# A change to a kernel

A Trainium2 kernel in raw Bass. Each change is traced through the code before it is run; then its result is given, and at the end why.

## The inputs

From the reference program:

~~~python
D_MODEL = 1024
BATCH = 1
SEQ = 512
DEPTH = 2
EPS = 1e-6
MLSTM_HEADS = 4
MLSTM_HEAD_DIM = 128
MLSTM_WIDTH = MLSTM_HEADS * MLSTM_HEAD_DIM
MLSTM_CHUNK = 128
CONV_GROUPS = 4
CONV_CH = D_MODEL // 2
CONV_K = 3
IN0_WIDTH = 4 * MLSTM_WIDTH + 2 * MLSTM_HEADS + 3 * CONV_CH
MIX0_WIDTH = MLSTM_WIDTH + CONV_CH
SB_HEADS = 16
SB_HEAD_DIM = D_MODEL // SB_HEADS
SB_BLOCK = 128
PEER_HEADS = 8
PEER_NKEYS = 128
PEER_EXPERTS = PEER_NKEYS * PEER_NKEYS
PEER_QDIM = 256
PEER_HALF = PEER_QDIM // 2
PEER_TOPK = 16
PEER_TOKEN_BLOCK = 128
kernel_name = "hybrid_mlstm_conv_stickbreak_peer"
_drawn_inputs = setup_inputs
def setup_inputs(seed: int = 0) -> dict:
    key = jax.random.key(seed)
    ks = iter(jax.random.split(key, 40))
    nrm = lambda shape, s: jax.random.normal(next(ks), shape, jnp.float32) * s
    gain = lambda n: 1.0 + 0.02 * jax.random.normal(next(ks), (n,), jnp.float32)
    D = D_MODEL
    inp = {}
    inp["x"] = nrm((BATCH, SEQ, D), 1.0)
    inp["c"] = nrm((BATCH, D), 1.0)
    inp["l0_ada_w"] = nrm((D, 6 * D), 0.2 * D ** -0.5)
    inp["l0_ada_b"] = nrm((6 * D,), 0.01)
    inp["l0_norm_mix"] = gain(D)
    inp["l0_w_in"] = nrm((D, IN0_WIDTH), D ** -0.5)
    inp["l0_b_igate"] = nrm((MLSTM_HEADS,), 0.5)
    inp["l0_b_fgate"] = jnp.linspace(3.0, 6.0, MLSTM_HEADS, dtype=jnp.float32) + nrm((MLSTM_HEADS,), 0.1)
    inp["l0_conv_w"] = nrm((CONV_K, CONV_CH), CONV_K ** -0.5)
    inp["l0_mlstm_norm"] = gain(MLSTM_WIDTH)
    inp["l0_w_out"] = nrm((MIX0_WIDTH, D), MIX0_WIDTH ** -0.5)
    inp["l0_norm_ffn"] = gain(D)
    inp["l0_peer_wq"] = nrm((D, PEER_HEADS * PEER_QDIM), D ** -0.5)
    inp["l0_peer_k1"] = nrm((PEER_NKEYS, PEER_HALF), PEER_HALF ** -0.5)
    inp["l0_peer_k2"] = nrm((PEER_NKEYS, PEER_HALF), PEER_HALF ** -0.5)
    inp["l0_peer_u"] = nrm((PEER_EXPERTS, D), D ** -0.5)
    inp["l0_peer_v"] = nrm((PEER_EXPERTS, D), PEER_HEADS ** -0.5)
    inp["l1_ada_w"] = nrm((D, 6 * D), 0.2 * D ** -0.5)
    inp["l1_ada_b"] = nrm((6 * D,), 0.01)
    inp["l1_norm_mix"] = gain(D)
    inp["l1_w_qkv"] = nrm((D, 3 * D), D ** -0.5)
    inp["l1_q_norm"] = gain(SB_HEAD_DIM)
    inp["l1_k_norm"] = gain(SB_HEAD_DIM)
    inp["l1_w_out"] = nrm((D, D), D ** -0.5)
    inp["l1_norm_ffn"] = gain(D)
    inp["l1_peer_wq"] = nrm((D, PEER_HEADS * PEER_QDIM), D ** -0.5)
    inp["l1_peer_k1"] = nrm((PEER_NKEYS, PEER_HALF), PEER_HALF ** -0.5)
    inp["l1_peer_k2"] = nrm((PEER_NKEYS, PEER_HALF), PEER_HALF ** -0.5)
    inp["l1_peer_u"] = nrm((PEER_EXPERTS, D), D ** -0.5)
    inp["l1_peer_v"] = nrm((PEER_EXPERTS, D), PEER_HEADS ** -0.5)
    return inp
def setup_inputs(seed=0):
    import zlib
    import numpy as np
    out = dict(_drawn_inputs(seed))
    spreads = {}
    factors = {'l0_b_igate': 43.312,
     'l0_mlstm_norm': 2.868,
     'l1_ada_b': 2.75,
     'l1_norm_mix': 3.281,
     'l1_q_norm': 6.577,
     'l1_k_norm': 6.454,
     'l1_norm_ffn': 10.156}
    for name, (base, spread) in spreads.items():
        noise = np.random.default_rng([zlib.crc32(name.encode()), seed]).standard_normal(out[name].shape)
        drawn = base * np.exp(spread * noise) if base else spread * noise
        out[name] = __import__('jax').numpy.asarray(drawn.astype(out[name].dtype))
    for name, factor in factors.items():
        out[name] = (out[name] * factor).astype(out[name].dtype)
    return out
~~~

## The kernel

This version passes the check below. Parts that the changes do not touch are left out, as marked.

~~~python
from contextlib import ExitStack
import concourse.bass as bass
from concourse import mybir
F32 = mybir.dt.float32
F32R = mybir.dt.float32r
BF16 = mybir.dt.bfloat16
U32 = mybir.dt.uint32
ALU = mybir.AluOpType
ACT = mybir.ActivationFunctionType
AX_X = mybir.AxisListType.X
ds = bass.ds
P = 128
SEQ = 512
D = 1024
DC = D // P
EPS = 1e-6
CH = SEQ // P
HEADS = 4
SB_HEADS = 16
# ... lines 20 to 25 left out
A_RING = 4
UNIT = 4
U_EARLY = 26
QUAD = 4
# ... lines 30 to 91 left out
RING = 4
# ... lines 93 to 96 left out
    layer = "d" * N_OUT + "a" * N_WQ + dense
    return "a" * N_IN + layer + "a" * N_QKV + layer
COUNTS = {"scores": N_WQ, "sc": N_WQ, "ranked": N_WQ, "gate_arg": 1, "gate_exp": 1, "ex": 3, "ex_tp": 3,
          "exT": 5, "hot": QUADS, "one": QUADS, "one_lo": QUADS, "gate_lo": 1, "g_mm": PAIRS_OF_TOKENS, "g_hi": PAIRS_OF_TOKENS, "g_out": PAIRS_OF_TOKENS, "stored0": 16 * PIECES * ((STORED + 1) // 2), "stored1": 16 * PIECES * (STORED // 2), "picked": 2,
          "h_rows": 1, "u_row": 16 * PICKS // U_ROWS, "v_row": 16 * PICKS // V_ROWS, "dotted": PICKS, "z_gel": 2,
          "added": PICKS, "acc": DENSE_C - 1, "y_rows": 2 * DENSE_C, "turned": DC,
          "gel_stored": 16 * (NKEYS // 4 - 1), "unit0": 16 * NKEYS // UNIT - 16, "unit1": 16 * NKEYS // UNIT, "product": NKEYS, "a_hi": NKEYS,
          "acted": NKEYS}
NORMS = ("n0", "f0", "n1", "f1")
# ... lines 106 to 113 stand in the diff
def normed(tag, name):
    def count(t):
        if t in HALVED:
            return DC + 2 if name in ("sq", "acc") else 2 * NORM_COUNTS[name]
        return NORM_COUNTS[name]
    return sum(count(t) for t in NORMS[:NORMS.index(tag)])
LOW_ROW = 32
# ... lines 121 to 138 stand in the diff
N_ADA = 10 * DC
ADA_SPARE = 4
# ... lines 141 to 147 left out
def build(nc, stream, x_t, c, ada, ada_b, gains, gate_b, conv_w, mnorm, keys, qk_norm, u0, v0, u1, v1, out_t):
# ... lines 149 to 151 left out
    place = [base]
    def sb(name, shape, dt=F32):
        size = mybir.dt.size(dt)
        for n in shape[1:]:
            size *= n
        t = nc.alloc_sbuf_tensor_at(name, shape, dt, offset=place[0])
        place[0] += -(-size // 64) * 64
        assert place[0] <= limit, (name, place[0], limit)
        return t
    ident = sb("ident", [P, P])
# ... lines 162 to 168 stand in the diff
    causal = sb("causal", [P, P])
    rowsel_at = place[0]
# ... lines 171 to 186 left out
    eps = sb("eps", [P, 1])
# ... lines 188 to 197 left out
    arena = place[0]
    place[0] = h_lo_at
    rowsel_f = sb("rowsel_f", [LOW_ROW + HEADS, HEADS, P])
    place[0] = arena
    KB = 1024
    ada_first = sb("ada_first", [P, DC, 2, D])
    place[0] = arena + 64 * KB
    sq = sb("sq", [P, 2, SEQ])
    acc = sb("acc", [P, SEQ])
    hw = sb("hw", [P, DC, SEQ])
    assert place[0] <= limit
    place[0] = arena
# ... lines 210 to 232 left out
    place[0] = arena + 82 * KB
    ada_more = sb("ada_more", [P, 2, D])
    qw, den_w = kT, vT
    place[0] = rrow_at
    num_sq = sb("num_sq", [P, 2, SEQ], F32R)
    ones_r = sb("ones_r", [P, P], F32R)
    place[0] = temp_at
# ... lines 240 to 245 left out
    place[0] = arena
# ... lines 247 to 250 left out
    qf = sb("qf", [P, 2, SEQ])
# ... lines 252 to 266 stand in the diff
    k_lo = sb("k_lo", [P, DC, SEQ], F32R)
    place[0] = hot_at
    qk_hi = sb("qk_hi", [P, 2, 2, SEQ], F32R)
    place[0] = rowsel_at
    negtri_r = sb("negtri_r", [P, P], F32R)
    negones_r = sb("negones_r", [P, P], F32R)
# ... lines 273 to 279 stand in the diff
    place[0] = arena
    pick = sb("pick", [P, TOPK, CH * PH, TOPK])
    place[0] = arena + N_WQ * SEQ * 4
# ... lines 283 to 294 left out
    place[0] = arena + N_WQ * SEQ * 4
# ... lines 296 to 298 left out
    place[0] = ranked_end
    assert place[0] <= limit - 4 * SEQ * 4
    place[0] = arena
# ... lines 302 to 307 left out
    place[0] = max(place[0], ranked_end)
# ... lines 309 to 313 left out
    place[0] = arena
    y_rows = sb("y_rows", [P, DENSE_C, D])
    place[0] = hot_at
    plane = sb("plane", [P, 2, QUAD, 2, NKEYS], F32R)
    gel_at = limit - 4 * DENSE_T * 4 - (limit % 64)
    place[0] = gel_at
    gel = sb("gel", [P, 4, DENSE_T])
    place[0] = arena
    gates = sb("gates", [P, 2, STORED, UNIT, BATCH])
    gin = sb("gin", [P, 2, UNIT, DENSE_T])
    place[0] = arena + 2 * NKEYS * BATCH * 4
# ... lines 325 to 327 left out
    place[0] = h_lo_at
    v_rows = sb("v_rows", [P, V_ROWS, D])
    place[0] = h_hi_at
# ... lines 331 to 334 left out
    banks = ctx.enter_context(nc.psum_tensor("banks", [P, RING, SEQ], F32))
    bank = [banks[:, i, :] for i in range(RING)]
    gbank = [ctx.enter_context(nc.psum_tensor(f"gbank{i}", [P, QUAD, 2, NKEYS], F32)) for i in range(2)]
    misc = [gbank[i // 2][:, 2 * (i % 2):2 * (i % 2) + 2].rearrange("p t n e -> p (t n e)") for i in range(4)]
    keys_at = bank[2][:, 0:NKEYS]
    high_part = bank[2][:, NKEYS:]
    h_rows = gbank[0][:].rearrange("p t n e -> p (t n e)")
    pair_sums = [b.rearrange("p (t n e) -> p t n e", t=PAIR, n=2) for b in (bank[3], misc[2], misc[3])]
    posf = gbank[1][:].rearrange("p (n t) m e -> p n (t m e)", n=2)
    sums = [[misc[2], misc[3]], [bank[2], bank[3]], [bank[0], bank[1]]]
    def square_sums_of(tag):
        return bank[3] if tag == "n1" else misc[0]
    sems = {}
    def S(name):
        if name not in sems:
            sems[name] = ctx.enter_context(nc.semaphore(name))
        return sems[name]
# ... lines 352 to 369 left out
    def _(sp_):
# ... lines 371 to 373 left out
        def load_x(q):
            rows = slice(2 * q, 2 * q + 2)
            sp_.dma_start(xT[:, rows, :], x_t[:, rows, :]).then_inc(S(f"x_landed{q}"), 16)
# ... lines 377 to 379 left out
        sp_.dma_start(cvec[:], c.partition_broadcast(P)).then_inc(S("c_landed"), 16)
# ... lines 381 to 393 left out
        def load_after(t, off=0):
            sp_.wait_ge(split_lo, t - RING + 1 + off)
# ... lines 396 to 405 left out
        def load_unit(layer, u):
            past = counted(layer)
            if u >= 2:
                sp_.wait_ge(S("acted"), past["acted"] + UNIT * (u - 1))
# ... lines 410 to 412 left out
            if u * UNIT >= KEPT:
                if u == 2:
                    for s in range(4):
                        sp_.wait_ge(S(f"gel_stored{s}"), past["gel_stored"] + 16 * (NKEYS // 4 - 1))
                sp_.dma_start(gin[:, u % 2, :, :], gel_dram[layer].rearrange("e p t -> p e t")[
                    :, own, :]).then_inc(S(f"unit{u % 2}"), 16)
        def stack_head(h):
# ... lines 420 to 427 stand in the diff
                for half, x in enumerate(pair):
                    rows = slice(HD * half, HD * half + HD)
                    sp_.dma_start(stacks[h % 2][rows, n, :].bitcast(F32), x[own, :].bitcast(F32)
                                  ).then_inc(S(f"stacked{h % 2}"), 16)
        done = RING
# ... lines 433 to 444 stand in the diff
            for s in range(2):
                sp_.wait_ge(S(f"stored{s}"), past[f"stored{s}"] + 16 * PIECES * ((STORED + 1 - s) // 2))
            for s in range(4):
                sp_.wait_ge(S(f"gel_stored{s}"), past["gel_stored"] + 16 * (2 * UNIT // 4))
# ... lines 449 to 456 left out
        sp_.wait_ge(S("out_stored"), 16 * DC)
    @block.gpsimd
    def _(pool):
        def link(ins, n=[0]):
            n[0] += 1
            ins.then_inc(S("pool_link"), 1)
            pool.wait_ge(S("pool_link"), n[0])
# ... lines 464 to 466 left out
        pool.memset(mean[:], 1.0 / D).then_inc(S("mean_ready"), 1)
# ... lines 468 to 476 left out
        link(pool.affine_select(out=sel, in_=sel, compare_op=ALU.not_equal, fill=1.0, base=0,
                                pattern=[[-1, HEADS], [0, P]], channel_multiplier=1))
# ... lines 479 to 537 left out
        def split_side(m, n):
# ... lines 539 to 541 left out
            x, lo = ((aq, q_lo), (ak, k_lo))[n]
# ... lines 543 to 568 left out
    def _(act):
# ... lines 570 to 576 left out
        def link(ins, n=[0]):
            n[0] += 1
            ins.then_inc(S("act_link"), 1)
            act.wait_ge(S("act_link"), n[0])
        def square(tag, k, x_ready):
            act.wait_ge(*x_ready)
            wait(act, S("norm_acc"), normed(tag, "acc") + k - 1)
            act.activation(sq[:, k % 2, :], xT[:, k, :], ACT.Square).then_inc(S("norm_sq"), 1)
        def ada_load(n):
            b = n % 4
            wait(act, S("ada_used"), n - 3)
            act.dma_start((ada_w, ada_more)[b // 2][:, b % 2, :], ada[2 * DC + n]).then_inc(S(f"ada{b}"), 16)
        def v_ada_load(i):
            act.wait_ge(S("ada_used"), 4 * DC + V_COL + max(i - 1, 0))
            act.dma_start(ada_w[:, i % 2, :], ada[6 * DC + V_COL + i]).then_inc(S(f"ada{i % 2}"), 16)
        def spare_load(tile, col, first, i):
            if i >= ADA_SPARE:
                act.wait_ge(S("ada_used"), 4 * DC + col + i - ADA_SPARE + 1)
            b = (first + i) % ADA_SPARE
# ... lines 596 to 602 stand in the diff
                act.wait_ge(S("const_ready"), 1)
                act.activation(rowsel[:], rowsel_f[:], ACT.Copy)
            if k in (5, 6):
# ... lines 606 to 615 stand in the diff
                               ).then_inc(S("norm_hi"), 1)
        norm("n0")
        ada_load(0)
        ada_load(1)
        def row_log():
# ... lines 621 to 623 left out
            act.activation(t1[:], t1[:], ACT.Ln, bias=1.0).then_inc(S("row_ln"), 1)
        def row_exps():
# ... lines 626 to 633 left out
            act.activation(emrow[:], emrow[:], ACT.Exp, scale=-1.0).then_inc(S("row_exp"), 1)
# ... lines 635 to 638 left out
        def head_work(h, step, beside=None):
            if step == 0:
# ... lines 641 to 644 left out
                act.activation(pt[:], pt[:], ACT.Exp, scale=-1.0).then_inc(S("d_exp"), 1)
            elif step == 2:
                act.wait_ge(S("den"), h + 1)
                act.activation(den_w[:, h, :], misc[1][:], ACT.Abs).then_inc(S("den_abs"), 1)
# ... lines 649 to 652 left out
                if beside is not None:
# ... lines 654 to 660 stand in the diff
        for m in range(N_IN):
# ... lines 662 to 674 left out
            elif which == 0:
                act.activation(qT[:, k, :], b[:], ACT.Copy, scale=float(P) ** -0.5).then_inc(e, 1)
# ... lines 677 to 691 left out
            if m == ADA_FROM - 1:
                act.wait_ge(S("norm_lo"), normed("n0", "lo") + DC)
# ... lines 694 to 708 left out
        def half_square(layer, m, half):
            own, tag = slice(half * HALF, half * HALF + HALF), f"f{layer}"
# ... lines 711 to 713 left out
                act.wait_ge(emptied_sem["d"], emptied("d", OUTP[layer] + m))
# ... lines 715 to 723 stand in the diff
            for k in range(DC):
                act.wait_ge(S("norm_y"), normed(tag, "y") + half * DC + k + 1)
                act.activation(h_hi[:, k, own], hw[:, k, own], ACT.Identity, bias=mod[:, l, part + k:part + k + 1]
                               ).then_inc(S("norm_hi"), 1)
        def projected_out(layer):
            for m in range(N_OUT):
# ... lines 730 to 740 left out
                    high(t + LEAD)
# ... lines 742 to 750 stand in the diff
            half_highs(layer, 0)
            half_root(layer, 1)
# ... lines 753 to 769 left out
            def u_tile(n, off=0, pairs=()):
# ... lines 771 to 776 left out
                act.activation(gel[:, s, :], bank[t % 2][:, 0:DENSE_T], ACT.Gelu).then_inc(emptied_sem["a"], 1)
# ... lines 778 to 786 left out
            first = 16
# ... lines 788 to 803 left out
            def low_planes(q):
# ... lines 805 to 807 left out
                for u in range(QUAD):
                    last = act.activation(plane[:, q % 2, u, 1, :], hot[:, q % 2, 1, u, :].bitcast(F32), ACT.Copy,
                                          scale=gate_lo[:, QUAD * q + u:QUAD * q + u + 1])
# ... lines 811 to 840 left out
            def gelu_rows(n):
                own = slice(n * Z_HALF, Z_HALF if n == 0 else PICKS)
                act.wait_ge(S("dotted"), past["dotted"] + own.stop)
                act.activation(z[:, own], z[:, own], ACT.Gelu).then_inc(S("z_gel"), 1)
            for v in range(NKEYS):
                if v == 0:
# ... lines 847 to 858 stand in the diff
                else:
# ... lines 860 to 863 left out
            if layer == 0:
                for k in range(DC):
                    square("n1", k, (emptied_sem["d"], emptied("d", t0 + 2 * NKEYS - DC + k)))
# ... lines 867 to 873 stand in the diff
        def root(m):
            act.wait_ge(S("qk_ss"), m + 1)
            act.activation(qrs[:], misc[2 + m % 2][:], ACT.Ln, bias=eps[:], scale=1.0 / HD).then_inc(S("qk_ln"), 1)
            act.wait_ge(S("qk_ln"), m + 1)
            act.activation(qrs[:], qrs[:], ACT.Exp, scale=-0.5).then_inc(S("qk_rstd"), 1)
# ... lines 879 to 882 left out
        def sticks(h, groups):
            for g in groups:
# ... lines 885 to 887 left out
                act.activation(zs, zs, ACT.Exp, scale=-1.0).then_inc(S("z_exp"), 1)
                act.wait_ge(S("z_exp"), GROUPS * h + g + 1)
                act.activation(zs, zs, ACT.Ln, bias=1.0).then_inc(S("z_ln"), 1)
        for m in range(N_QKV):
# ... lines 892 to 898 left out
            if m < 2 * DC:
                wait(act, S("qk_done"), m - 1)
# ... lines 901 to 904 left out
            else:
                if m < 2 * DC + 2:
                    act.wait_ge(S("qk_done"), m - 1)
# ... lines 908 to 944 left out
    def _(pe):
        def tile(t, hi, lo, off=0, ready=None, width=SEQ, more=None):
# ... lines 947 to 978 left out
        def v_tile(layer, v):
# ... lines 980 to 986 left out
            hi, lo = w_hi[:, t % RING, :], w_lo[:, t % RING, :]
            for c in range(DENSE_C):
                own = slice(c * P, (c + 1) * P)
                ah, al = a_hi[:, v % A_RING, own], a_lo[:, v % A_RING, own]
                for a, w in ((ah, hi), (al, hi), (ah, lo)):
                    for half in range(2):
                        mm = pe.matmul(sums[c][half][:], a, w[:, half * SEQ:(half + 1) * SEQ],
                                       start=(v == 0 and a is ah and w is hi), stop=(v == NKEYS - 1 and w is lo))
# ... lines 995 to 1000 stand in the diff
            pe.wait_ge(S("added"), past["added"] + PICKS)
            pe.wait_ge(S("y_rows"), past["y_rows"] + 2 * DENSE_C)
            for k in range(DC):
                if k >= 4:
                    pe.wait_ge(emptied_sem["d"], emptied("d", DENSE[layer] + 2 * NKEYS - DC + k - 4))
                own = slice(k * P, (k + 1) * P)
                for c in range(CH):
# ... lines 1008 to 1033 stand in the diff
                pe.wait_ge(emptied_sem[EVAC[t - RING]], emptied(EVAC[t - RING], t - RING))
        def highs(t, k, first):
            w = slice(k * P, (k + 1) * P)
            pe.matmul(bank[t % RING][:], w_hi[:, t % RING, w], h_hi[:, k, :], start=first, stop=False)
            pe.matmul(bank[t % RING][:], w_lo[:, t % RING, w], h_hi[:, k, :], start=False, stop=False)
# ... lines 1039 to 1043 left out
        def ends_and_first(layer):
            tag, ends, t0 = f"f{layer}", OUTP[layer] + N_OUT - 2, WQ[layer]
            def own(half):
                return slice(half * HALF, half * HALF + HALF)
# ... lines 1048 to 1051 left out
            def end_half(t, half):
                for k in range(DC):
                    product(t, k, w_hi, h_hi, half, start=(k == 0))
                    product(t, k, w_hi, h_lo, half)
# ... lines 1056 to 1077 stand in the diff
                    for t in (t0, t0 + 1):
                        product(t, k, w_hi, h_hi, half, start=(k == 0))
                        product(t, k, w_lo, h_hi, half)
            def first_lows(half):
                for t in (t0, t0 + 1):
                    for k in range(DC):
                        if t == t0:
                            pe.wait_ge(S("norm_lo"), normed(tag, "lo") + half * DC + k + 1)
                        last = product(t, k, w_hi, h_lo, half, stop=(k == DC - 1))
                    if half:
                        last.then_inc(tile_done, 1)
            begin(ends)
            end_half(ends, 0)
            begin(ends + 1)
            end_half(ends + 1, 0)
# ... lines 1093 to 1104 stand in the diff
        def first_tiles(tag, t0):
            for t in (t0, t0 + 1):
                begin(t)
                for k in range(DC):
                    if t == t0:
                        pe.wait_ge(S("norm_hi"), normed(tag, "hi") + k + 1)
                    highs(t, k, k == 0)
            for t in (t0, t0 + 1):
                for k in range(DC):
                    if t == t0:
                        pe.wait_ge(S("norm_lo"), normed(tag, "lo") + k + 1)
                    lows(t, k, k == DC - 1)
        def ring_by_rows(t0, ks, by_rows, hi_ready, lo_ready):
# ... lines 1118 to 1126 left out
            for t in range(t0, t0 + RING):
                for k in ks[by_rows:]:
                    if t == t0:
                        hi_ready(k)
                    highs(t, k, False)
                    if t == t0:
# ... lines 1133 to 1139 stand in the diff
                wait(pe, S("hm"), h)
                for k in range(CH - 1):
                    last = pe.transpose(misc[2][:, k * P:(k + 1) * P], kT[:, h, k * P:(k + 1) * P], ident[:])
# ... lines 1143 to 1249 left out
        def peer(layer):
# ... lines 1251 to 1309 left out
            for v in range(NKEYS):
# ... lines 1311 to 1317 stand in the diff
            wait(pe, S("qk_ln"), m - 1)
# ... lines 1319 to 1328 left out
        def logits(h, blocks=(3, 2, 1, 0)):
            q, k_hi, k_lo_ = (stacks[h % 2][:, n, :] for n in range(3))
            pe.wait_ge(S(f"stacked{h % 2}"), STACKED * (h // 2 + 1))
            for j in blocks:
# ... lines 1333 to 1337 left out
                if j == 2:
                    both = [P, 2, P]
                    diag = zgroup(h, 0)[:, 0:2 * P].rearrange("p (j t) -> p j t", j=2)
                    pe.matmul(diag, identb[:], masked[:].unsqueeze(1).to_broadcast(both), start=False, stop=True,
                              skip_group_check=True).then_inc(S("z"), 1)
                elif j < 2:
                    pe.matmul(zq(h, j, j)[:, 0:P], identb[:], masked[:], start=False, stop=True,
                              skip_group_check=True).then_inc(S("z"), 1)
        for m in range(N_QKV):
            if m == 0:
                first_tiles("n1", QKV1)
# ... lines 1349 to 1363 left out
        def log_weights(h):
            pe.wait_ge(S("sp"), GROUPS * (h + 1))
            for n in (3, 2, 1, 0):
                if n != 2:
                    pe.wait_ge(S("sp_hi"), GROUPS * h + GROUP_OF[n] + 1)
                for part_ in (sp_hi, sp_lo):
                    if n != 2 and part_ is sp_lo:
                        pe.wait_ge(S("sp_lo"), GROUPS * h + GROUP_OF[n] + 1)
                    last = pe.matmul(zq(h, n, n), negtri_r[:], part_[:, from_key(n)], start=False, stop=True,
                                     skip_group_check=True)
# ... lines 1374 to 1404 left out
    def _(dve):
        links = [0]
        def link(ins):
            links[0] += 1
            ins.then_inc(S("dve_link"), 1)
            dve.wait_ge(S("dve_link"), links[0])
        def ada_dot(row, dst):
            dve.tensor_tensor_reduce(row, row, cvec[:], 1.0, 0.0, ALU.mult, ALU.add, dst).then_inc(S("ada_used"), 1)
        def v_mod_dot(i):
            dve.wait_ge(S(f"ada{i % 2}"), 16 * (DC + i // 2 + 1))
            ada_dot(ada_w[:, i % 2, :], mod[:, 1, V_COL + i:V_COL + i + 1])
        def spare_dot(tile, col, r):
            b = r % ADA_SPARE
            dve.wait_ge(S(f"ada_part{b}"), 16 * (r // ADA_SPARE + 2))
            dve.tensor_tensor_reduce(tile[:, b, :], tile[:, b, :], cvec[:], 1.0, 0.0, ALU.mult, ALU.add,
                                     mod[:, 1, col:col + 1]).then_inc(S("ada_used"), 1)
# ... lines 1421 to 1425 left out
        def add_square(tag, k):
            dve.wait_ge(S("norm_sq"), normed(tag, "sq") + k + 1)
            if k == 0:
                dve.tensor_copy(acc[:], sq[:, 0, :]).then_inc(S("norm_acc"), 1)
            else:
                dve.wait_ge(S("norm_acc"), normed(tag, "acc") + k)
                dve.tensor_tensor(acc[:], acc[:], sq[:, k % 2, :], ALU.add).then_inc(S("norm_acc"), 1)
        def first_lows(t):
# ... lines 1434 to 1448 stand in the diff
            for k in range(DC):
                dve.scalar_tensor_tensor(out=hw[:, k, :], in0=xT[:, k, :], scalar=scol[:, n, k:k + 1], in1=misc[1][:],
                                         op0=ALU.mult, op1=ALU.mult).then_inc(S("norm_y"), 1)
            for k in range(DC):
                dve.wait_ge(S("norm_y"), normed(tag, "y") + k + 1)
                dve.wait_ge(S("norm_hi"), normed(tag, "hi") + k + 1)
                dve.scalar_tensor_tensor(out=h_lo[:, k, :], in0=hw[:, k, :], scalar=mod[:, l, part + k:part + k + 1],
                                         in1=h_hi[:, k, :].bitcast(F32), op0=ALU.add, op1=ALU.subtract
                                         ).then_inc(S("norm_lo"), 1)
# ... lines 1458 to 1479 left out
        link(dve.scalar_tensor_tensor(out=gain_b[:], in0=adab[:, 0, DC:2 * DC], scalar=1.0, in1=gain[:, 0, :],
                                      op0=ALU.add, op1=ALU.mult))
# ... lines 1482 to 1484 left out
        for t in range(2):
# ... lines 1486 to 1492 stand in the diff
                                     in1=h_hi[:, k, :].bitcast(F32), op0=ALU.add, op1=ALU.subtract
                                     ).then_inc(S("norm_lo"), 1)
        for k in range(DC):
# ... lines 1496 to 1498 left out
            dve.scalar_tensor_tensor(out=hw[:, k, :], in0=xT[:, k, :], scalar=scol[:, 0, k:k + 1], in1=misc[1][:],
                                     op0=ALU.mult, op1=ALU.mult).then_inc(S("norm_y"), 1)
# ... lines 1501 to 1514 left out
        link(dve.scalar_tensor_tensor(out=scanb[:, 0, :, H:], in0=lf[:], scalar=0.0, in1=t1[:],
                                      op0=ALU.min, op1=ALU.subtract))
# ... lines 1517 to 1559 left out
        def head_work(h, step):
            w0, w1, w2, hm = pt[:], qw[:, h, :], den_w[:, h, :], qT[:, h, :]
            if step == 0:
# ... lines 1563 to 1574 left out
                dve.tensor_tensor(by_chunk(w0), by_chunk(w0), causal[:].unsqueeze(1).to_broadcast([P, CH, P]),
                                  ALU.mult).then_inc(S("pt"), 1)
            elif step == 1:
                dve.wait_ge(S("iw_mm"), h + 1)
                dve.tensor_tensor(w1, qT[:, h, :], misc[2][:], ALU.mult).then_inc(S("qw"), 1)
# ... lines 1580 to 1596 left out
            else:
# ... lines 1598 to 1601 left out
                if h == HEADS - 1:
                    for k in range(HEADS):
                        dve.wait_ge(S("conv_hi"), k + 1)
                        dve.tensor_tensor(h_lo[:, HEADS + k, :], chT[:, k, :], h_hi[:, HEADS + k, :].bitcast(F32),
# ... lines 1606 to 1613 stand in the diff
            dve.scalar_tensor_tensor(out=qT[:, h, :], in0=qT[:, h, :], scalar=mnormc[:, h:h + 1],
                                     in1=oT[:, h, :], op0=ALU.mult, op1=ALU.mult).then_inc(S("mix"), 1)
# ... lines 1616 to 1620 left out
        def convolve(k):
# ... lines 1622 to 1629 left out
            dve.tensor_tensor(y, y, cbT[:, k, :], ALU.mult).then_inc(S("conv"), 1)
# ... lines 1631 to 1644 left out
        dve.wait_ge(S("ada_used"), 4 * DC)
# ... lines 1646 to 1661 left out
        def half_add(layer, half):
            own = slice(half * HALF, half * HALF + HALF)
            tag = f"f{layer}"
# ... lines 1665 to 1678 stand in the diff
            for k in range(DC):
                dve.scalar_tensor_tensor(out=hw[:, k, own], in0=xT[:, k, own], scalar=scol[:, 2 * layer + 1, k:k + 1],
                                         in1=misc[1][:, own], op0=ALU.mult, op1=ALU.mult).then_inc(S("norm_y"), 1)
        def half_low(layer, half, k):
            own, tag = slice(half * HALF, half * HALF + HALF), f"f{layer}"
            l, part = SHIFT[tag]
            dve.wait_ge(S("norm_y"), normed(tag, "y") + half * DC + k + 1)
            dve.wait_ge(S("norm_hi"), normed(tag, "hi") + half * DC + k + 1)
            dve.scalar_tensor_tensor(out=h_lo[:, k, own], in0=hw[:, k, own], scalar=mod[:, l, part + k:part + k + 1],
                                     in1=h_hi[:, k, own].bitcast(F32), op0=ALU.add, op1=ALU.subtract
                                     ).then_inc(S("norm_lo"), 1)
        def output(layer):
            for m in range(N_OUT - 2):
# ... lines 1692 to 1694 left out
                if layer == 0 and 3 <= m < N_OUT - 3:
                    for n in (2 * m - 6, 2 * m - 5):
                        spare_dot(ada_out, n, n)
            add_square(f"f{layer}", N_OUT - 3)
            half_update(layer, N_OUT - 2, 0)
# ... lines 1700 to 1719 stand in the diff
                half_low(layer, 1, k)
# ... lines 1721 to 1842 left out
            def product(n, off=0):
# ... lines 1844 to 1854 left out
                dve.tensor_tensor(x[:, REST:], x[:, REST:], stage[:, STORED % 2, (n - KEPT) % NKEYS, :],
                                  ALU.mult).then_inc(S("product"), 1)
            def a_low(n, off=0):
                hi, lo = a_hi[:, n % A_RING, :], a_lo[:, n % A_RING, :]
# ... lines 1859 to 1878 left out
            for v in range(NKEYS):
# ... lines 1880 to 1884 left out
                    dot(dot_beside(v))
# ... lines 1886 to 1893 stand in the diff
                else:
# ... lines 1895 to 1898 left out
            for k in range(DC):
                t = DENSE[layer] + 2 * NKEYS - DC + k
                dve.wait_ge(S("turned"), past["turned"] + k + 1)
                dve.wait_ge(emptied_sem["d"], emptied("d", t) - DC)
# ... lines 1903 to 1916 stand in the diff
            dve.tensor_tensor(qsq_lo[:], qsq[:, m % 2, :], qsq_hi[:, m % 2, :].bitcast(F32),
                              ALU.subtract).then_inc(S("qsq_lo"), 1)
        square_low(0)
        for m in range(2 * DC):
# ... lines 1921 to 1925 left out
            dve.scalar_tensor_tensor(out=(aq, ak)[which][:, k, :], in0=qf[:, m % 2, :],
                                     scalar=qkn[:, which:which + 1], in1=qrs[:], op0=ALU.mult, op1=ALU.mult
# ... lines 1928 to 1934 stand in the diff
        columns(3, 1, 3 * DC)
# ... lines 1936 to 2014 left out
~~~

## The check

Each version is built for the chip and then run in the instruction-level simulator with its race detector on. The run must end, and the outputs must be finite and agree with the reference within bounds. A version can fail by a data race, a semaphore race, a deadlock, NaN or inf, wrong values, a read of memory that it has not written, or a refusal by the build. The simulator fills memory that was never written with NaN and refuses most reads of bytes that still belong to an earlier tile.

## Change 1, to the kernel above

~~~diff
--- before.py
+++ after.py
@@ -106,8 +106,8 @@
 HALVED = ("f0", "f1")
 HALF = SEQ // 2
 HALF_CH = CH // 2
-NORM_COUNTS = {"sq": DC, "acc": DC, "var": 1, "std": 1, "root": 1, "rstd": 1, "y": DC, "hi": DC, "lo": DC}
-BY_VECTOR = {"n0": 0, "n1": DC // 2}
+NORM_COUNTS = {"sq": DC, "acc": DC, "ln": 1, "rstd": 1, "y": DC, "hi": DC, "lo": DC}
+SUMMED_BESIDE = DC // 2
 SHIFT = {"n0": (0, 0), "f0": (0, 3 * DC), "n1": (1, 0), "f1": (1, 3 * DC)}
 def counted(layer):
     return {name: n * layer for name, n in COUNTS.items()}
@@ -121,18 +121,18 @@
 KEY_AT = [sum(SEQ - n * P for n in range(j + 1, CH)) for j in range(CH)]
 KEPT_KEYS = sum(SEQ - n * P for n in range(CH))
 STACKED = 6 * 16
-STACK_FROM = (21, 24)
+STACK_FROM = (21, 24, 27)
 HEAD_AT = (20, 22)
 def dots_of(m):
-    if 2 <= m < 8:
+    if 2 <= m < 14:
         return range(m - 2, m - 1)
-    return range(2 * m - 10, 2 * m - 8) if 8 <= m < 17 else range(0)
+    return range(2 * m - 16, 2 * m - 14) if 14 <= m < 20 else range(0)
 def from_key(j):
     return slice(KEY_AT[j], KEY_AT[j] + SEQ - j * P)
 GROUPS = 3
 GROUP_OF = (2, 1, 0, 0)
 GROUP_KEYS = (slice(0, from_key(2).stop), from_key(1), from_key(0))
-OUT_DOTS, V_DOTS, QKV_DOTS = 6, 18, 24
+OUT_DOTS, V_DOTS, QKV_DOTS = 4, 20, 24
 V_COL = OUT_DOTS
 QKV_COL = V_COL + V_DOTS
 assert QKV_COL + QKV_DOTS == ADA
@@ -162,7 +162,6 @@
     identb = sb("identb", [P, P], BF16)
     ones = sb("ones", [P, P])
     mean = sb("mean", [P, 1])
-    root_mean = sb("root_mean", [P, CH])
     halfones = sb("halfones", [P, P])
     negtri = sb("negtri", [P, P])
     masked = sb("masked", [P, P], BF16)
@@ -252,15 +251,15 @@
     qsq = sb("qsq", [P, 2, SEQ])
     qrs = sb("qrs", [P, SEQ])
     qsq_hi = sb("qsq_hi", [P, 2, SEQ], F32R)
+    assert place[0] <= arena + 62 * KB
+    place[0] = arena + 86 * KB
     qsq_lo = sb("qsq_lo", [P, SEQ], F32R)
-    assert place[0] <= arena + 64 * KB
     place[0] = work_at
     att = sb("att", [P, 2, KEPT_KEYS])
     sp = sb("sp", [P, 2, KEPT_KEYS])
     sp_hi = sb("sp_hi", [P, KEPT_KEYS], F32R)
     sp_lo = sb("sp_lo", [P, KEPT_KEYS], F32R)
     stacks = [None, sb("stack1", [P, 3, SEQ], F32R)]
-    assert place[0] >= arena + 80 * KB
     stacks[0] = sb("stack0", [P, 3, SEQ], F32R)
     place[0] = arena
     q_lo = sb("q_lo", [P, DC, SEQ], F32R)
@@ -273,7 +272,7 @@
     half_r = sb("half_r", [P, P], F32R)
     place[0] = arena
     ada_out = sb("ada_out", [P, ADA_SPARE, D])
-    place[0] = arena + 64 * KB
+    place[0] = arena + 62 * KB
     ada_mid = sb("ada_mid", [P, ADA_SPARE, D])
     place[0] = arena
     sc = sb("sc", [P, N_WQ, CH, NKEYS])
@@ -420,8 +419,6 @@
             m, own = h // 2, slice(HD * (h % 2), HD * (h % 2) + HD)
             sp_.wait_ge(S("qk_lo"), 2 * m + 2)
             wait(sp_, S("z"), GROUPS * (h - 1))
-            if h == 1:
-                sp_.wait_ge(S("ada_used"), N_ADA)
             sides = ((qk_hi[:, m % 2, 0, :], q_lo[:, m, :]), (qk_hi[:, m % 2, 1, :], qk_hi[:, m % 2, 1, :]),
                      (k_lo[:, m, :], k_lo[:, m, :]))
             for n, pair in enumerate(sides):
@@ -433,12 +430,12 @@
         for layer in range(2):
             past, v0_ = counted(layer), DENSE[layer] + NKEYS
             if layer:
-                for h in range(2):
+                for h in range(len(STACK_FROM)):
                     loads(done, QKV1 + STACK_FROM[h])
                     stack_head(h)
                     done = QKV1 + STACK_FROM[h]
                 loads(done, OUT1 + LEAD + RING)
-                for h in range(2, SB_HEADS):
+                for h in range(len(STACK_FROM), SB_HEADS):
                     stack_head(h)
                 done = OUT1 + LEAD + RING
             loads(done, DENSE[layer] + FIRST_UNIT_AT + UNIT_LEAD)
@@ -596,7 +593,7 @@
             act.dma_start(tile[:, b, :], ada[6 * DC + col + i]).then_inc(S(f"ada_part{b}"), 16)
         act.wait_ge(S("c_landed"), 16)
         act.activation(cvec[:], cvec[:], ACT.Silu).then_inc(S("silu"), 1)
-        act.preload_act_table_set("sqrt_and_others")
+        act.preload_act_table_set("natural_log_exp_and_others")
         for k in range(DC):
             square("n0", k, (S(f"x_landed{k // 2}"), 16))
             if k == 2:
@@ -606,10 +603,15 @@
                 high(k - 5)
         for t in range(2, RING):
             high(t)
+        def rstd(tag, own, squares, n=0):
+            act.wait_ge(S("norm_acc"), normed(tag, "acc") + squares)
+            act.activation(misc[1][:, own], square_sums_of(tag)[:, own], ACT.Ln, bias=eps[:]
+                           ).then_inc(S("norm_ln"), 1)
+            act.wait_ge(S("norm_ln"), normed(tag, "ln") + n + 1)
+            act.activation(misc[1][:, own], misc[1][:, own], ACT.Exp, scale=-0.5).then_inc(S("norm_rstd"), 1)
         def norm(tag):
             l, part = SHIFT[tag]
-            act.wait_ge(S("norm_var"), normed(tag, "var") + 1)
-            act.activation(root_mean[:], root_mean[:], ACT.Sqrt).then_inc(S("norm_std"), 1)
+            rstd(tag, slice(0, SEQ), DC)
             for k in range(DC):
                 act.wait_ge(S("norm_y"), normed(tag, "y") + k + 1)
                 act.activation(h_hi[:, k, :], hw[:, k, :], ACT.Identity, bias=mod[:, l, part + k:part + k + 1]
@@ -654,7 +656,9 @@
                     high(beside)
             elif step == 3:
                 act.wait_ge(S("hm_var"), h + 1)
-                act.activation(den_w[:, h, :], den_w[:, h, :], ACT.Sqrt).then_inc(S("hm_std"), 1)
+                act.activation(den_w[:, h, :], den_w[:, h, :], ACT.Ln).then_inc(S("hm_ln"), 1)
+                act.wait_ge(S("hm_ln"), h + 1)
+                act.activation(den_w[:, h, :], den_w[:, h, :], ACT.Exp, scale=-0.5).then_inc(S("hm_rstd"), 1)
         def conv_high(k):
             act.wait_ge(S("conv"), k + 1)
             act.activation(h_hi[:, HEADS + k, :], chT[:, k, :], ACT.Copy).then_inc(S("conv_hi"), 1)
@@ -715,9 +719,7 @@
             act.wait_ge(S("norm_acc"), normed(tag, "acc") + m - 1)
             act.activation(sq[:, m % 2, own], xT[:, m, own], ACT.Square).then_inc(S("norm_sq"), 1)
         def half_root(layer, half):
-            own, tag = slice(half * HALF_CH, half * HALF_CH + HALF_CH), f"f{layer}"
-            act.wait_ge(S("norm_var"), normed(tag, "var") + half + 1)
-            act.activation(root_mean[:, own], root_mean[:, own], ACT.Sqrt).then_inc(S("norm_std"), 1)
+            rstd(f"f{layer}", slice(half * HALF, half * HALF + HALF), DC + 2 * half, half)
         def half_highs(layer, half):
             own, tag = slice(half * HALF, half * HALF + HALF), f"f{layer}"
             l, part = SHIFT[tag]
@@ -742,9 +744,6 @@
                 square(f"f{layer}", m, (emptied_sem["d"], emptied("d", t)))
                 if layer == 0 and m == 0:
                     for i in range(ADA_SPARE):
-                        spare_load(ada_out, 0, 0, i)
-                elif layer == 0 and m == 3:
-                    for i in range(ADA_SPARE, OUT_DOTS):
                         spare_load(ada_out, 0, 0, i)
         def peer(layer):
             past = counted(layer)
@@ -847,12 +846,14 @@
                     gelu_rows(0)
                 if v == Z_AT:
                     gelu_rows(1)
+                    if layer == 0:
+                        act.preload_act_table_set("natural_log_exp_and_others")
                 high(t0 + NKEYS + v + LEAD)
                 n = v + V_AHEAD
                 if n < NKEYS:
                     a_high(n)
-                if layer == 0 and v % 7 == 0 and v // 7 < V_DOTS:
-                    v_ada_load(v // 7)
+                if layer == 0 and v % 6 == 0 and v // 6 < V_DOTS:
+                    v_ada_load(v // 6)
             def summed(c):
                 if c < DENSE_C - 1:
                     act.wait_ge(S("acc"), past["acc"] + c + 1)
@@ -867,7 +868,6 @@
         projected_out(0)
         peer(0)
         norm("n1")
-        act.preload_act_table_set("natural_log_exp_and_others")
         act.activation(negtri_r[:], negtri[:], ACT.Copy)
         act.activation(negones_r[:], ones[:], ACT.Copy, scale=-1.0).then_inc(S("neg"), 1)
         act.activation(half_r[:], halfones[:], ACT.Copy).then_inc(S("half_r"), 1)
@@ -995,6 +995,10 @@
                 if v == NKEYS - 1 and c < DENSE_C - 1:
                     mm.then_inc(S("acc"), 1)
             mm.then_inc(tile_done, 1)
+        def sum_square(tag, k):
+            pe.wait_ge(S("norm_sq"), normed(tag, "sq") + k + 1)
+            pe.matmul(square_sums_of(tag)[:], mean[:].to_broadcast([P, P]), sq[:, k % 2, :], start=(k == 0),
+                      stop=(k == DC - 1), skip_group_check=True).then_inc(S("norm_acc"), 1)
         def turn_sums(layer):
             past = counted(layer)
             pe.wait_ge(S("dotted"), past["dotted"] + PICKS)
@@ -1008,26 +1012,8 @@
                     rows = y_rows[:, c, own] if c < DENSE_C else fetched[:, own]
                     last = pe.transpose(misc[k % 4][:, c * P:(c + 1) * P], rows, ident[:])
                 last.then_inc(S("turned"), 1)
-        def norm(tag):
-            first, out = BY_VECTOR[tag], square_sums_of(tag)
-            if first:
-                pe.wait_ge(S("norm_acc"), normed(tag, "acc") + first)
-                for c in range(CH):
-                    pe.matmul(out[:, c:c + 1], acc[:, c * P:(c + 1) * P], mean[:], start=(c == 0), stop=False,
-                              skip_group_check=True)
-            for k in range(first, DC):
-                pe.wait_ge(S("norm_sq"), normed(tag, "sq") + k + 1)
-                for c in range(CH):
-                    last = pe.matmul(out[:, c:c + 1], sq[:, k % 2, c * P:(c + 1) * P], mean[:],
-                                     start=(k == 0 and c == 0), stop=(k == DC - 1), skip_group_check=True)
-                last.then_inc(S("norm_acc"), 1)
-            if tag == "n0":
-                pe.wait_ge(S("const_ready"), 1)
-            pe.wait_ge(S("norm_root"), normed(tag, "root") + 1)
-            for c in range(CH):
-                last = pe.matmul(misc[1][:, c * P:(c + 1) * P], root_mean[:, c:c + 1].to_broadcast([P, P]), ident[:],
-                                 start=True, stop=True)
-            last.then_inc(S("norm_rstd"), 1)
+                if layer == 0 and k >= DC - SUMMED_BESIDE:
+                    sum_square("n1", k - DC + SUMMED_BESIDE)
         def begin(t):
             pe.wait_ge(split_lo, t + 1)
             if t >= RING:
@@ -1056,22 +1042,12 @@
                     last = product(t, k, w_lo, h_hi, half, stop=(k == DC - 1))
                 last.then_inc(tile_done if half else S("half_done"), 1)
             def sums_of(half):
-                out, chunks = misc[0], range(half * HALF_CH, half * HALF_CH + HALF_CH)
+                out, each = misc[0][:, own(half)], mean[:].to_broadcast([P, P])
                 pe.wait_ge(S("norm_acc"), normed(tag, "acc") + DC - 1 + 2 * half)
-                for c in chunks:
-                    pe.matmul(out[:, c:c + 1], acc[:, c * P:(c + 1) * P], mean[:], start=(c == 0), stop=False,
-                              skip_group_check=True)
+                pe.matmul(out, each, acc[:, own(half)], start=True, stop=False, skip_group_check=True)
                 pe.wait_ge(S("norm_sq"), normed(tag, "sq") + DC + 2 * half)
-                for c in chunks:
-                    last = pe.matmul(out[:, c:c + 1], sq[:, 1, c * P:(c + 1) * P], mean[:], start=False, stop=True,
-                                     skip_group_check=True)
-                last.then_inc(S("norm_acc"), 1)
-            def spread(half):
-                pe.wait_ge(S("norm_root"), normed(tag, "root") + half + 1)
-                for c in range(half * HALF_CH, half * HALF_CH + HALF_CH):
-                    last = pe.matmul(misc[1][:, c * P:(c + 1) * P], root_mean[:, c:c + 1].to_broadcast([P, P]), ident[:],
-                                     start=True, stop=True)
-                last.then_inc(S("norm_rstd"), 1)
+                pe.matmul(out, each, sq[:, 1, own(half)], start=False, stop=True, skip_group_check=True
+                          ).then_inc(S("norm_acc"), 1)
             def first_highs(half):
                 for k in range(DC):
                     pe.wait_ge(S("norm_hi"), normed(tag, "hi") + half * DC + k + 1)
@@ -1093,12 +1069,10 @@
             end_half(ends, 1)
             sums_of(0)
             end_half(ends + 1, 1)
-            spread(0)
             sums_of(1)
             begin(t0)
             begin(t0 + 1)
             first_highs(0)
-            spread(1)
             first_lows(0)
             first_highs(1)
             first_lows(1)
@@ -1133,7 +1107,9 @@
                         lo_ready(k)
                     lows(t, k, k == ks[-1])
         pe.wait_ge(S("mean_ready"), 1)
-        norm("n0")
+        for k in range(DC):
+            sum_square("n0", k)
+        pe.wait_ge(S("const_ready"), 1)
         def head_work(h, step):
             if step == 0:
                 wait(pe, S("hm_var"), h)
@@ -1311,7 +1287,8 @@
                 v_tile(layer, v)
             turn_sums(layer)
         peer(0)
-        norm("n1")
+        for k in range(SUMMED_BESIDE, DC):
+            sum_square("n1", k)
         def square_sums(m):
             pe.wait_ge(S("half_r"), 1)
             pe.wait_ge(S("qsq_lo"), m + 1)
@@ -1434,15 +1411,7 @@
             dve.wait_ge(split_hi, t + 1)
             dve.tensor_tensor(w_lo[:, t, :], raw[:, t, :], w_hi[:, t, :].bitcast(F32), ALU.subtract
                               ).then_inc(split_lo, 1)
-        def root(tag):
-            dve.wait_ge(S("norm_acc"), normed(tag, "acc") + DC)
-            dve.tensor_scalar(root_mean[:], square_sums_of(tag)[:, 0:CH], EPS, None, ALU.add).then_inc(S("norm_var"), 1)
-            if tag == "n0":
-                first_lows(2)
-            dve.wait_ge(S("norm_std"), normed(tag, "std") + 1)
-            dve.reciprocal(root_mean[:], root_mean[:]).then_inc(S("norm_root"), 1)
-            if tag == "n0":
-                first_lows(3)
+        def rstd_ready(tag):
             dve.wait_ge(S("norm_rstd"), normed(tag, "rstd") + 1)
         def norm(tag, n):
             l, part = SHIFT[tag]
@@ -1486,7 +1455,9 @@
             first_lows(t)
         first_dots(2)
         first_columns(2)
-        root("n0")
+        for t in range(2, RING):
+            first_lows(t)
+        rstd_ready("n0")
         def first_low(k):
             dve.wait_ge(S("norm_hi"), normed("n0", "hi") + k + 1)
             dve.scalar_tensor_tensor(out=h_lo[:, k, :], in0=hw[:, k, :], scalar=mod[:, 0, k:k + 1],
@@ -1606,8 +1577,7 @@
                                           ALU.subtract).then_inc(S("conv_lo"), 1)
                     for k in range(HEADS - 1):
                         mix_low(k)
-                dve.wait_ge(S("hm_std"), h + 1)
-                link(dve.reciprocal(w2, w2))
+                dve.wait_ge(S("hm_rstd"), h + 1)
                 link(dve.tensor_tensor(hm, hm, w2, ALU.mult))
         def mix(h):
             dve.wait_ge(emptied_sem["a"], N_IN - HEADS + h + 1)
@@ -1665,14 +1635,6 @@
             dve.wait_ge(S("norm_sq"), normed(tag, "sq") + DC - 1 + 2 * half)
             dve.wait_ge(S("norm_acc"), normed(tag, "acc") + DC - 2 + 2 * half)
             dve.tensor_tensor(acc[:, own], acc[:, own], sq[:, 0, own], ALU.add).then_inc(S("norm_acc"), 1)
-        def half_mean(layer, half):
-            own = slice(half * HALF_CH, half * HALF_CH + HALF_CH)
-            dve.wait_ge(S("norm_acc"), normed(f"f{layer}", "acc") + DC + 2 * half)
-            dve.tensor_scalar(root_mean[:, own], misc[0][:, own], EPS, None, ALU.add).then_inc(S("norm_var"), 1)
-        def half_root(layer, half):
-            own = slice(half * HALF_CH, half * HALF_CH + HALF_CH)
-            dve.wait_ge(S("norm_std"), normed(f"f{layer}", "std") + half + 1)
-            dve.reciprocal(root_mean[:, own], root_mean[:, own]).then_inc(S("norm_root"), 1)
         def half_scaled(layer, half):
             own, tag = slice(half * HALF, half * HALF + HALF), f"f{layer}"
             dve.wait_ge(S("norm_rstd"), normed(tag, "rstd") + half + 1)
@@ -1700,20 +1662,12 @@
             half_add(layer, 0)
             half_update(layer, N_OUT - 1, 0)
             half_update(layer, N_OUT - 2, 1)
-            half_mean(layer, 0)
             half_add(layer, 1)
-            half_root(layer, 0)
-            if layer == 0:
-                for n in range(OUT_DOTS - 2, OUT_DOTS):
-                    spare_dot(ada_out, n, n)
             half_update(layer, N_OUT - 1, 1)
         def peer(layer):
             past = counted(layer)
             half_scaled(layer, 0)
-            half_mean(layer, 1)
-            half_low(layer, 0, 0)
-            half_root(layer, 1)
-            for k in range(1, DC):
+            for k in range(DC):
                 half_low(layer, 0, k)
             half_scaled(layer, 1)
             for k in range(DC):
@@ -1886,8 +1840,8 @@
                 add_row(v)
                 if v + V_AHEAD < NKEYS:
                     a_low(v + V_AHEAD)
-                if layer == 0 and v % 7 == 2 and v // 7 < V_DOTS:
-                    v_mod_dot(v // 7)
+                if layer == 0 and v % 6 == 2 and v // 6 < V_DOTS:
+                    v_mod_dot(v // 6)
             def summed(c):
                 if c < DENSE_C - 1:
                     dve.wait_ge(S("acc"), past["acc"] + c + 1)
@@ -1903,14 +1857,12 @@
                 dve.scalar_tensor_tensor(out=xT[:, k, :], in0=misc[k % 4][:],
                                          scalar=g1p[:, 2 * layer + 1, k:k + 1], in1=xT[:, k, :], op0=ALU.mult,
                                          op1=ALU.add).then_inc(emptied_sem["d"], 1)
-                if layer == 0 and 0 < k <= BY_VECTOR["n1"]:
-                    add_square("n1", k - 1)
         output(0)
         peer(0)
         dve.wait_ge(S("ada_used"), 4 * DC + 2 * DC)
         link(biased(0, 2 * DC))
         link(columns(2, 1, 0))
-        root("n1")
+        rstd_ready("n1")
         norm("n1", 2)
         def square_low(m):
             dve.wait_ge(emptied_sem["a"], emptied("a", QKV1 + m))
@@ -1928,7 +1880,7 @@
                                      ).then_inc(S("qk_done"), 1)
             for i in dots_of(m - 1):
                 spare_dot(ada_mid, QKV_COL + i, OUT_DOTS + i)
-        for i in [*dots_of(2 * DC - 1), *dots_of(2 * DC)]:
+        for i in range(dots_of(2 * DC - 1).start, QKV_DOTS):
             spare_dot(ada_mid, QKV_COL + i, OUT_DOTS + i)
         dve.wait_ge(S("ada_used"), N_ADA)
         link(biased(2 * DC, 6 * DC))
~~~

### Trace

1. The hunks, in order.
- `NORM_COUNTS`: var, std, root give way to `ln`; `SUMMED_BESIDE` = 4.
- `STACK_FROM` gains 27; `dots_of` is respaced; `OUT_DOTS, V_DOTS` become 4, 20.
- `root_mean` is removed.
- `qsq_lo` moves to arena + 86 KiB; `ada_mid` moves from 64 to 62 KiB; one assert changes, one goes.
- `stack_head` loses `wait_ge(S("ada_used"), N_ADA)` at h == 1; three heads are now stacked among the loads.
- ScalarE: preloads move; new `rstd` (Ln, then Exp, into `misc[1]`); head step 3 and `half_root` use Ln and Exp; `spare_load` at m == 3 goes; `v_ada_load` every 6.
- TensorE: new `sum_square`, called in `turn_sums`, after it, and for n0; `sums_of` rewritten; `norm` and `spread` go, with their waits.
- VectorE: `root`, `half_mean`, `half_root`, the reciprocal, two `spare_dot` calls and `add_square("n1")` go; `v_mod_dot` every 6; the tail loop of `spare_dot` is rewritten.

2. Dot counts. `N_ADA` = 80 = 32 + 4 + 20 + 24. `dots_of(m - 1)` for m = 0..15 gives i = 0..11 (arguments 2..13) and 12, 13 (argument 14). `dots_of(15).start` = 14, so the tail runs 14..23: 24 dots. `output` keeps m = 3, 4, n = 0..3, equal to the four loads. `v // 6 < 20` ends at v = 114 (load) and 116 (dot), both under 128. `wait_ge(S("ada_used"), 4 * DC + 2 * DC)` = 48 still falls inside 32 + 24. `spare_dot` for r = 4 waits 16·3, for r = 27 waits 16·8 on `ada_part3`. The matching ScalarE loads are in lines left out.

3. n0 sums. ScalarE `square` k waits `norm_acc` ≥ k − 1 before rewriting slot k % 2; `sum_square` waits `norm_sq` ≥ k + 1 and increments on the matmul itself. The output is one bank of 512 fp32 columns, the stationary operand `mean` broadcast along the free dimension, both operands fp32 in SBUF. `mean` is covered by `pe.wait_ge(S("mean_ready"), 1)`. `rstd` waits `norm_acc` ≥ 8, writes `misc[1]`, and Exp waits `norm_ln` ≥ 1. `bias=eps[:]` is a new early read; the writer of `eps` is in lines left out.

4. Counts of `ln` and `rstd`: `normed` gives 0, 1, 3, 4 for n0, f0, n1, f1. `rstd("f0", .., half)` waits 2, then 3; n1 waits 4; f1 waits 5, 6. Each equals the running number of Ln activations. `rstd_ready` and `half_scaled` wait the same numbers on `norm_rstd`.

5. n1 sums beside `turn_sums`. Base `acc` = 8 + 10 = 18. At k = 4 TensorE waits the emptying of tile 0, transposes, then `sum_square("n1", 0)` waits `norm_sq` ≥ 19, given by `square("n1", 0)` after the same emptying. Square 2 waits `norm_acc` ≥ 19, met at k = 4. At k = 7 `sum_square` 3 needs square 3, which needs `norm_acc` ≥ 20 from k = 5. No cycle forms. The group sits in `bank[3]` and the transposes in `misc`, so the written bits survive. `bank[3]` is also `sums[1][1]`; the transposes come after `wait_ge(S("y_rows"), ..+ 2 * DENSE_C)`, which follows its evacuation. ScalarE's write of `misc[1]` waits `norm_acc` ≥ 26, hence square 7, hence VectorE's emptying of tile 7, after its read of `misc[1]` at k = 5.

6. Is `bank[3]` overwritten before Ln reads it? `first_tiles("n1", QKV1)` waits `norm_hi` before its first matmul, and `norm_hi` follows `norm_y`, `norm_rstd` and Ln. The chain closes it. For n0 the later writers of `misc[0]` sit behind the same `norm_hi` chain.

7. Halved norm, `misc[0]`. `sums_of(0)` writes columns 0..255 and brings `norm_acc` to base + 8. ScalarE Ln(0) then reads those columns. `sums_of(1)` writes columns 256..511 of the same bank with `start=True`. Does it wait for Ln(0)? It waits `norm_acc` ≥ base + 9, which is `half_add(layer, 1)`. That add waits `norm_sq` ≥ base + 9 and `norm_acc` ≥ base + 8. Before the change `half_mean(layer, 0)` stood ahead of it on VectorE and `spread(0)` waited `norm_root`; both are gone. The second matmul waits `norm_sq` ≥ base + 10. The order of `half_square` and `half_root(layer, 0)` on ScalarE is in lines left out. If square 9 comes before `half_root(0)`, the first matmul of `sums_of(1)` has no printed wait tied to Ln(0). The Trainium skill, "PSUM — Partial Sum Buffer", states that two engines on one bank and quadrant collide even at disjoint columns. The old order can be bounded: Sqrt(0) needed `half_mean(0)`, and `half_add(1)` followed it, so square 9 (6, half 1) could stand either side. Square 10 waits `emptied` of `half_update(7, 1)`, and old `half_root(0)` on VectorE preceded that update, so old Sqrt(0) preceded square 10. That guards only the second matmul; the first stays open on the printed lines.

8. Halved norm, `misc[1]`. ScalarE now writes it directly. `rstd` half 1 writes columns 256..511 after `norm_acc` ≥ base + 10. VectorE `half_scaled(layer, 0)` reads columns 0..255 of that bank. The printed order is `half_highs(layer, 0)`, then `half_root(layer, 1)`, and `half_highs` waits `norm_y` ≥ base + 8 at k = 7 before its last activation. All eight reads are complete by then. Exp(0) is complete before those reads through `norm_rstd`.

9. Head step 3. `hm` is multiplied by exp(−0.5·ln w), the old 1/sqrt(w). Exp waits `hm_ln`; VectorE waits `hm_rstd`. Ln and Exp share the preloaded set according to the Trainium skill, "ScalarE: Activation LUTs", whose measured exp error of 165 ULP is about 2e-5 relative.

10. Placement. `KEPT_KEYS` = 1280, so `att`, `sp`, `sp_hi`, `sp_lo` take 10240 + 10240 + 5120 + 5120 = 30720 bytes, each stack 6144. The old assert put the end of `stack1` at 80 KiB or above, with `ada_mid` at 64..80 and the wait for h == 1. `ada_mid` now spans 62..78 KiB. `work_at` is in lines left out. If it is 48 KiB, `stack1` spans 78..84 and overlaps only the old range, which matches the removed wait; `stack0` spans 84..90, and `qsq_lo` at 86..88 lies inside it. `stack_head(0)` waits `qk_lo` ≥ 2 and is issued after the loads up to QKV1 + 21, which wait `split_lo`. Whether that implies the last `square_sums` (m = 15) has read `qsq_lo` depends on `loads` and `split_side`, left out. Correction to the premise: nothing printed fixes 48 KiB, so this overlap is not established.

11. Third stack. `stack_head(2)` waits `qk_lo` ≥ 4 and `z` ≥ 3, the completed logits of head 0, before refilling `stacks[0]`. Loads from QKV1 + 27 now queue behind it. `HEAD_AT` = (20, 22) places head 0 at tile 20, whose weights are issued earlier, so no cycle shows. Reuse of `qk_hi` slot 1 is governed by lines left out.

12. Weighing. Counts, cycles and operands close. No fault is certain. The riskiest new access is the first matmul of `sums_of(1)` into `misc[0]` beside Ln(0). `half_add(1)`'s wait on `norm_sq` closes it only if square 9 follows `half_root(0)`. The removal of `spread(0)` took away the one printed wait ordering the first-half root ahead of `sums_of(1)`, and no printed line replaces it. `half_add(1)` fires on the same count as Ln(0), so the two are unordered on the printed lines. The forecast is a PSUM bank race in f0, with a pass as the close alternative.

Verdict before the run: it fails with a data race (chance of passing: 48 in 100).

### Result

The version failed with a data race.

~~~text
PsumBankConflict: PSUM bank conflict (core 0): PE WRITE(gbank0) and the earlier Activation READ(gbank0) both use PSUM bank 4, partitions 0-31, and nothing orders them: the earlier instruction is Activation instruction #198 and engine PE is only synchronized with Activation instructions through #197.
Prior Instruction I-4479 : ACT Activation wait:S[norm_acc]>=16 out=[dt.float32@gbank0_set+512:[[1024, 128], [1, 256]]] in=[dt.float32@gbank0_set:[[1024, 128], [1, 256]], dt.float32@eps_73_set:[[1, 128], [1, 1]], 1, 0] func=ActivationFunctionType.Ln  update:S[norm_ln]++1
Current Instruction I-12041 :  PE Matmult wait:S[norm_acc]>=17 out=[dt.float32@gbank0_set+256:[[1024, 128], [1, 256]]] in=[dt.float32@acc_84_set+256:[[512, 128], [1, 256]], dt.float32@mean_52_set:[[1, 128], [0, 128]]] start_tensor_calc=True stop_tensor_calc=False tile_size=(128, 128) tile_position=(0, 0) 
~~~

## Trying a fix

Step 7 found this. I-4479 is `Ln` of half 0 reading columns 0..255 of `misc[0]` after `norm_acc` >= 16. I-12041 is the first matmul of `sums_of(1)`, after `norm_acc` >= 17. That matmul must wait for this `Ln`, counted by `norm_ln`, in f0 and f1.

~~~diff
--- before.py
+++ after.py
@@ -1045,4 +1045,5 @@
                 out, each = misc[0][:, own(half)], mean[:].to_broadcast([P, P])
                 pe.wait_ge(S("norm_acc"), normed(tag, "acc") + DC - 1 + 2 * half)
+                pe.wait_ge(S("norm_ln"), normed(tag, "ln") + half)
                 pe.matmul(out, each, acc[:, own(half)], start=True, stop=False, skip_group_check=True)
                 pe.wait_ge(S("norm_sq"), normed(tag, "sq") + DC + 2 * half)
~~~

`normed` gives `ln` 1 for f0 and 4 for f1, so half 1 waits for 2 and 5, the completed `Ln` of half 0. That `Ln` needs only `sums_of(0)`, and the printed waits ahead of it need nothing from `sums_of(1)`, so no cycle is expected. The `Ln` of half 1 follows `sums_of(1)`, so the count is ordered. The remaining risk is a hidden fault in the moved `qsq_lo`, `ada_mid` or early stacks. Chance of passing: 72 in 100.

The patched version failed with a data race.

~~~text
RaceCondition: Single-core race (core 0)
WRITE(stack0_126) without proper synchronization with prior op WRITE(qsq_lo_120) which is DVE instruction #2303, but this WRITE is only synchronized with DVE instructions through #2296. The current op is SDMA packets on HWDGE queue of SP (qSPDynamicHW) engines 0,1,2,3,4,5,6,7,8,9,10,11,12,13,14,15 (#408 on engine 0).
Prior Instruction I-31793 : DVE TensorTensor wait:S[emptied_a]>=187 out=[dt.float32r@qsq_lo_120_set:[[512, 128], [1, 512]]] in=[dt.float32@qsq_117_set+512:[[1024, 128], [1, 512]], dt.float32@qsq_hi_119_set+512:[[1024, 128], [1, 512]]] op=AluOpType.subtract  update:S[qsq_lo]++1
[cut]
~~~

### A second try, on top of the first

The bank conflict is gone; a race that it hid shows. `stack_head(0)` is likely the writer of `stack0`, over `qsq_lo` at arena + 86 KiB, suspected in step 10. Its DMA is covered only through DVE #2296; the write of `qsq_lo` is #2303. `qk_lo` >= 2 covers tile 0 alone, and loads follow `split_lo`, which can run ahead. The change moved `qsq_lo` there. The last write and TensorE's last read must come first: `qk_ss` >= 2 * DC gives both, since `square_sums` waits for `qsq_lo`. The removed `ada_used` wait also reached ScalarE's sticks through `stacked1`. With `work_at` likely 48 KiB, `sp` lies over `ada_mid`, now from 62 KiB, so `sticks(0)` waits for all dots instead. Putting that wait on SP could hold back tiles that ScalarE needs before its loads.

~~~diff
--- before.py
+++ after.py
@@ -420,4 +420,6 @@
             sp_.wait_ge(S("qk_lo"), 2 * m + 2)
             wait(sp_, S("z"), GROUPS * (h - 1))
+            if h == 0:
+                sp_.wait_ge(S("qk_ss"), 2 * DC)
             sides = ((qk_hi[:, m % 2, 0, :], q_lo[:, m, :]), (qk_hi[:, m % 2, 1, :], qk_hi[:, m % 2, 1, :]),
                      (k_lo[:, m, :], k_lo[:, m, :]))
@@ -882,4 +884,6 @@
                            ACT.Copy).then_inc(S("av_out"), 1)
         def sticks(h, groups):
+            if h == 0:
+                act.wait_ge(S("ada_used"), N_ADA)
             for g in groups:
                 own = GROUP_KEYS[g]
~~~

`qk_ss` reaches 16 once tile 15's sums are done, and tiles up to 20 are likely requested before `stack_head(0)`, so SP should not deadlock. The last `dots_of` entry is m = 19 and head 0 starts at 20, so the adaLN loads likely precede `sticks(0)`, and the 80 dots need nothing from it. The left-out loops are the risk, with other overlaps of the moved tiles or an early third stack. Chance of passing: 73 in 100.

The patched version passed the check.

The run shows that nothing else fails the check with all three waits in place; the patched version was not run on a chip. The `norm_ln` and `qk_ss` waits cure the two reported faults. The `sticks` wait rests on a guessed `work_at` and left-out loops, was not tested alone, and may only add order. "`qk_lo` >= 2 covers tile 0 alone" is false: `split_side(m, n)` takes the q and the k side, so 2 covers both sides of pair 0.

## Why change 1 failed

The PSUM rule cited in step 7 decides the first fault: two engines on one bank and quadrant collide even at disjoint columns. In the passing kernel VectorE read this bank in `half_mean(layer, 0)`, ahead of `half_add(layer, 1)`, and `spread(0)`, issued before `sums_of(1)`, waited `norm_root`, which followed that read. A chip would be harmed if the two overlapped in time: overlap raises `PSUM_COLLISION` and can give the reader wrong data (not run).

The second fault has another rule. Where two SBUF tensors share bytes, the later one's first write to the shared bytes, here by DMA, has to be ordered after the earlier one's last write and last read of them. Before the change `qsq_lo` lay below arena + 64 KiB, and the assert put the start of `stack0` at arena + 80 KiB or above, so the two shared nothing.

The trace in hindsight. Step 7 decided the first fault, and its base + 8 and base + 9 agree with the message. It left open whether square 9 precedes `half_root(0)`, in left-out lines. The message settles it: the matmul's wait reaches square 9 through `half_add(1)`, yet covers Activation only through #197, so square 9 comes before `Ln`, #198. Steps 3 (`eps`), 10 and 11 rested on left-out lines. Step 10 withdrew its overlap of `stack0` and `qsq_lo` as not established; the second run confirms the overlap and the missing order, though not a `work_at` of exactly 48 KiB. The first failing run had stopped before it. The patched version passed with both ordered.

To carry over. When a PSUM read moves to another engine, or a step carrying a wait is deleted, in a computation split into column halves of one bank, follow the next half's first matmul wait back to the completion increment of the reader or of a later compute instruction on the reader's engine. Disjoint columns of the same bank and quadrant do not separate two engines. When a tensor is moved in SBUF, check it against every tensor that shares its new bytes: the later one's first write to the shared bytes must be ordered after the earlier one's last write and last read of them.
